# A change to a kernel

A Trainium2 kernel in raw Bass. Each change is traced through the code before it is run; then its result is given, and at the end why.

## The inputs

From the reference program:

~~~python
D_MODEL = 2048
BATCH = 1
SEQ = 512
DEPTH = 1
CONV_GROUPS = 8
CONV_WIDTH = D_MODEL // 2
CONV_K = 3
SGU_GROUPS = 8
SGU_WIDTH = D_MODEL // 2
SGU_GROUP_DIM = SGU_WIDTH // SGU_GROUPS
CHUNK = 128
N_BRANCH = 2
BRANCH_WIDTH = CONV_WIDTH
D_IN = 3 * CONV_WIDTH + 2 * SGU_WIDTH + N_BRANCH * D_MODEL
N_EXPERT_GROUPS = 4
EXPERTS_PER_GROUP = 8
N_EXPERTS = N_EXPERT_GROUPS * EXPERTS_PER_GROUP
TOP_K = 2
D_EXPERT = D_MODEL // 4
MOE_BLOCK = 128
EPS = 1e-6
kernel_name = "hybrid_conv_sgu_hmoe_block"
_drawn_inputs = setup_inputs
def setup_inputs(seed: int = 0) -> dict:
    key = jax.random.key(seed)
    ks = jax.random.split(key, 24)
    def nrm(k, shape, scale):
        return jax.random.normal(k, shape, jnp.float32) * scale
    d = D_MODEL
    return {
        "x": nrm(ks[0], (BATCH, SEQ, d), 1.0),
        "norm1_g": 1.0 + nrm(ks[1], (DEPTH, d), 0.02),
        "w_in": nrm(ks[2], (DEPTH, d, D_IN), d ** -0.5),
        "b_gate": nrm(ks[3], (DEPTH, N_BRANCH * d), 0.02),
        "conv_w": nrm(ks[4], (DEPTH, CONV_K, CONV_WIDTH), CONV_K ** -0.5),
        "ln_v_g": 1.0 + nrm(ks[5], (DEPTH, SGU_WIDTH), 0.02),
        "ln_v_b": nrm(ks[6], (DEPTH, SGU_WIDTH), 0.02),
        "sgu_w": nrm(ks[7], (DEPTH, SGU_GROUPS, CHUNK, CHUNK), CHUNK ** -0.5),
        "sgu_b": 1.0 + nrm(ks[8], (DEPTH, SGU_GROUPS, CHUNK), 0.02),
        "w_branch": nrm(ks[9], (DEPTH, N_BRANCH, BRANCH_WIDTH, d), BRANCH_WIDTH ** -0.5),
        "w_out": nrm(ks[10], (DEPTH, d, d), d ** -0.5),
        "norm2_g": 1.0 + nrm(ks[11], (DEPTH, d), 0.02),
        "router_g": nrm(ks[12], (DEPTH, d, N_EXPERT_GROUPS), d ** -0.5),
        "router_g_b": nrm(ks[13], (DEPTH, N_EXPERT_GROUPS), 0.01),
        "router_e": nrm(ks[14], (DEPTH, d, N_EXPERTS), d ** -0.5),
        "router_e_b": nrm(ks[15], (DEPTH, N_EXPERTS), 0.01),
        "w_gate": nrm(ks[16], (DEPTH, N_EXPERTS, d, D_EXPERT), d ** -0.5),
        "w_up": nrm(ks[17], (DEPTH, N_EXPERTS, d, D_EXPERT), d ** -0.5),
        "w_down": nrm(ks[18], (DEPTH, N_EXPERTS, D_EXPERT, d), D_EXPERT ** -0.5),
        "final_g": 1.0 + nrm(ks[19], (d,), 0.02),
    }
def setup_inputs(seed=0):
    import zlib
    import numpy as np
    out = dict(_drawn_inputs(seed))
    spreads = {}
    factors = {'b_gate': 3.573,
     'ln_v_g': 18.981,
     'ln_v_b': 21.524,
     'sgu_b': 14.431,
     'router_g_b': 17.749,
     'router_e_b': 22.021,
     'final_g': 8.479,
     'norm2_g': 4.738}
    for name, (base, spread) in spreads.items():
        noise = np.random.default_rng([zlib.crc32(name.encode()), seed]).standard_normal(out[name].shape)
        drawn = base * np.exp(spread * noise) if base else spread * noise
        out[name] = __import__('jax').numpy.asarray(drawn.astype(out[name].dtype))
    for name, factor in factors.items():
        out[name] = (out[name] * factor).astype(out[name].dtype)
    return out
~~~

## The kernel

This version passes the check below. Parts that the changes do not touch are left out, as marked.

~~~python
from contextlib import ExitStack
import concourse.bass as bass
from concourse import mybir
P = 128
F32 = mybir.dt.float32
F32R = mybir.dt.float32r
BF16 = mybir.dt.bfloat16
I32 = mybir.dt.int32
ALU = mybir.AluOpType
ACT = mybir.ActivationFunctionType
AX = mybir.AxisListType.X
EPS = 1e-6
CB = 512
CK = 2
RAW_SLOTS = 4
SPLIT_SLOTS = 2
EK = 4
CAP = 64
MAX_OVER = 16
RING = 8
def hybrid_block(nc, x, norm1_g, mixer_w, b_gate, conv_w, ln_v_g, ln_v_b, sgu_w, sgu_b,
                 norm2_g, router_w, router_b, expert_w, final_g, consts, out):
    _, N, D = x.shape
    W = ln_v_g.shape[1]
    G = sgu_w.shape[1]
    KT, NT, WT = D // P, N // P, W // P
    KC, WC = KT // CK, WT // CK
    DB, WB = D // CB, W // CB
    MB = CB // P
    assert NT == 4 and MB == 4 and sgu_w.shape[2] == P
    EG = 4
    E = router_w.shape[2] - EG
    EPG = E // EG
    PAIRS = E // 2
    assert CAP + (P // E) * 2 * CAP >= N and 2 * N // (CAP + 1) < MAX_OVER
    KX = D // (EK * P)
    DX = D // CB
# ... lines 38 to 40 left out
    x_v = x[0].rearrange("(m p) d -> p m d", p=P)
# ... lines 42 to 45 left out
    Q_MERGE = Q_U + WB * KC
    Q_OUT = Q_MERGE + DB * 2 * (KC + WC)
    Q_END = Q_OUT + DB * KC
    with ExitStack() as ctx:
        def sb(name, shape, dt=F32):
            return ctx.enter_context(nc.sbuf_tensor(name, shape, dt))
        def sem(name):
            return ctx.enter_context(nc.semaphore(name))
        const = sb("const", [P, consts.shape[1]])
        ident, wide = const[:, 0:P], const[:, P:5 * P]
        iota_c = const[:, 5 * P:5 * P + CAP]
        iota_u = const[:, 5 * P + CAP:5 * P + CAP + MAX_OVER]
        desc_g = const[:, 5 * P + CAP + MAX_OVER:5 * P + CAP + MAX_OVER + EG]
        desc_e = const[:, 5 * P + CAP + MAX_OVER + EG:5 * P + CAP + MAX_OVER + EG + EPG]
        constb = sb("constb", [P, 4, P], BF16)
        before, ones, cand_e, cand_r = (constb[:, k] for k in range(4))
        pos = sb("pos", [P, NT, E])
        w32 = sb("w32", [P, NT, E])
        pc, wc = sb("pc", [P, NT, 2]), sb("wc", [P, NT, 2])
        wsl = sb("wsl", [P, 1])
        over_n, over_e = sb("over_n", [1, 1], I32), sb("over_e", [1, MAX_OVER], I32)
# ... lines 67 to 73 stand in the diff
        bnst = sb("bnst", [P, NT, 2, 6])
        bnag = sb("bnag", [P, NT, 2])
        BASE = 24544
        assert nc.sbuf_base <= BASE, nc.sbuf_base
        def at(name, shape, dt, kib):
            return nc.alloc_sbuf_tensor_at(name, shape, dt, offset=BASE + int(kib * 1024))
        xh, xl = at("xh", [P, KT, N], F32R, 0), at("xl", [P, KT, N], F32R, 32)
        mh, ml = at("mh", [P, KT, N], F32R, 0), at("ml", [P, KT, N], F32R, 32)
        yah, yal = at("yah", [P, WT, N], F32R, 64), at("yal", [P, WT, N], F32R, 80)
        ybh, ybl = at("ybh", [P, WT, N], F32R, 96), at("ybl", [P, WT, N], F32R, 112)
        xnat = at("xnat", [P, NT, D], F32, 64)
        g1bc = at("g1bc", [P, D], F32, 96)
        wsraw = at("wsraw", [P, G, P], F32, 104)
        cbuf = at("cbuf", [P, MB, N], F32, 96)
        xc = at("xc", [P, MB, N + 2], F32, 104)
        lng, lnb = at("lng", [P, W], F32, 116), at("lnb", [P, W], F32, 120)
        h = at("h", [P, NT, D], F32, 64)
        v = at("v", [P, NT, W], F32, 128)
        wst = at("wst", [P, G, P], F32, 144)
        sgub = at("sgub", [P, G, P], F32, 148)
        mx = at("mx", [P, MB, N], F32, 152)
        mrg = at("mrg", [P, KT, N], F32, 128)
        raw = at("raw", [P, RAW_SLOTS, CK, CB], F32, 160)
        wh = at("wh", [P, SPLIT_SLOTS, CK, CB], F32R, 176)
        wl = at("wl", [P, SPLIT_SLOTS, CK, CB], F32R, 184)
# ... lines 99 to 105 stand in the diff
        hh, sl = at("hh", [P, CB], F32, 56), at("sl", [P, CB], F32, 58)
        ht = at("ht", [P, EK, P], F32, 60)
        selb = at("selb", [P, NT, P], BF16, 62)
        self_ = at("self_", [P, NT, P], F32, 160)
        selt = at("selt", [P, NT, P], F32R, 162)
        yh, yl = at("yh", [P, 2, CB], F32R, 164), at("yl", [P, 2, CB], F32R, 168)
        fgbc = at("fgbc", [P, D], F32, 176)
        place = [192 * 1024]
        def rt(name, shape, dt=F32):
            t = nc.alloc_sbuf_tensor_at(name, shape, dt, offset=BASE + place[0])
            n = 4 if dt == F32 else 2
            for k in shape[1:]:
# ... lines 118 to 131 left out
        m32b = rt("m32b", [P, NT, E], BF16)
        msum = rt("msum", [P, E])
        m128 = rt("m128", [P, E, P // E], BF16)
# ... lines 135 to 138 left out
        unit_ohb = rt("unit_ohb", [P, MAX_OVER], BF16)
        over_nf = rt("over_nf", [P, 1])
        ps = ctx.enter_context(nc.psum_tensor("ps", [P, 8, CB], F32))
        x_in = [sem(f"x_in{m}") for m in range(NT)]
        g1_in = sem("g1_in")
        ws_in = sem("ws_in")
        small_in = sem("small_in")
# ... lines 146 to 151 stand in the diff
        hi_done, lo_done, pe_chunk = sem("hi_done"), sem("lo_done"), sem("pe_chunk")
        set_free = [sem("set_free0"), sem("set_free1")]
        v_gelu, v_ready = sem("v_gelu"), sem("v_ready")
        pad_zero = sem("pad_zero")
        ya_ready, yb_ready = sem("ya_ready"), sem("yb_ready")
        mixed_done, u_ready, u_used = sem("mixed_done"), sem("u_ready"), sem("u_used")
# ... lines 158 to 165 stand in the diff
            sem(n) for n in ("mask_ready", "rank_done", "active_ready", "prefix_done", "unit_ready", "table_done",
                             "table_ready"))
        ring_in = [sem(f"ring_in{s}") for s in range(RING)]
        sel_ready, gat_done, xg_done, seltr_done, selt_done = (
            sem(n) for n in ("sel_ready", "gat_done", "xg_done", "seltr_done", "selt_done"))
        used, silu_done, h_done, htr_done, ht_ready = (
            sem(n) for n in ("used", "silu_done", "h_done", "htr_done", "ht_ready"))
        yh_done, y_split, cb_done, add_done, moe_done = (
            sem(n) for n in ("yh_done", "y_split", "cb_done", "add_done", "moe_done"))
        out_ready = sem("out_ready")
        dve_step = sem("dve_step")
        stored = sem("stored")
        CREDITS = ((set_free[0], 1), (set_free[1], 1), (u_used, 1), (mrg_sum, 1), (sg_ready, 1), (h_ready[0], 1),
                   (h_ready[1], 1), (xg_done, 2), (y_split, 2), (add_done, NT), (cb_done, 5), (h_done, 1))
# ... lines 180 to 182 left out
        def _(sp):
            for m in range(NT):
                sp.dma_start(xnat[:, m], x_v[:, m]).then_inc(x_in[m], 16)
                if m == 0:
                    sp.dma_start(g1bc[:], norm1_g.partition_broadcast(P).rearrange("p o d -> p (o d)")).then_inc(g1_in, 16)
            def chunk(q, s):
                sp.dma_start(raw[:, s], mixer_w[bass.ds(q, 1)].rearrange("o p f -> (o p) f")).then_inc(raw_in[s], 16)
            for s in range(RAW_SLOTS):
                chunk(s, s)
            with sp.Fori(1, Q_OUT // RAW_SLOTS) as i:
# ... lines 193 to 200 stand in the diff
                    chunk(i * RAW_SLOTS + s, s)
            def expert_chunk(q, s):
# ... lines 203 to 210 stand in the diff
                for c in (2 * (i - lead), 2 * (i - lead) + 1):
                    expert_chunk((c % 2) * LX + c // 2, c)
            with sp.Fori(tail, Q_END // RAW_SLOTS) as i:
                out_chunks(i)
            sp.wait_ge(pe_chunk, Q_END)
            sp.dma_start(g2bc[:], norm2_g.partition_broadcast(P).rearrange("p o d -> p (o d)")).then_inc(g2_in, 16)
            def unit_chunks(u, first, last, expert):
                for c in range(first, last):
                    sp.wait_ge(used, u * USED + (c // 2 - RING // 2 + 1))
                    expert_chunk(expert(c % 2) * LX + c // 2, c % RING)
            with sp.Fori(0, PAIRS - 1) as u:
                unit_chunks(u, RING, 2 * LX, lambda ab: u * 2 + ab)
                unit_chunks(u + 1, 0, RING, lambda ab: u * 2 + (2 + ab))
            for c in range(RING, 2 * LX):
                sp.wait_ge(used, (PAIRS - 1) * USED + c // 2 - RING // 2 + 1)
                expert_chunk((E - 2 + c % 2) * LX + c // 2, c % RING)
            sp.wait_ge(sel_ready, 1)
            sp.dma_start(fgbc[:], final_g.partition_broadcast(P).rearrange("p o d -> p (o d)")).then_inc(fg_in, 16)
            sp.wait_ge(table_ready, 1)
            n_over = sp.value_load(over_n[0:1, 0:1], min_val=0, max_val=MAX_OVER - 1)
            with sp.Fori(0, MAX_OVER - 1) as i:
                with sp.If(i < n_over):
                    e = sp.value_load(over_e[0:1, bass.ds(i, 1)], min_val=0, max_val=E - 1)
                    for l in range(LX):
                        sp.wait_ge(used, (i + PAIRS) * USED + (l - RING // 2 + 1))
                        expert_chunk(e * LX + l, 2 * l % RING)
            for m in range(NT):
                sp.wait_ge(out_ready, m + 1)
                sp.dma_start(out_v[:, m], h[:, m]).then_inc(stored, 16)
            sp.wait_ge(stored, 16 * NT)
        @block.gpsimd
        def _(pool):
            pool.wait_ge(ws_in, 16)
            nc.gpsimd.affine_select(out=wsraw[:], in_=wsraw[:], compare_op=ALU.is_ge, fill=0.0, base=0,
                                    pattern=[[0, G], [-1, P]], channel_multiplier=1).then_inc(ws_masked, 1)
            with pool.Fori(0, Q_END // RAW_SLOTS) as i:
                for c in range(RAW_SLOTS):
                    pool.wait_ge(hi_done, i * RAW_SLOTS + c + 1)
# ... lines 249 to 280 stand in the diff
                else:
                    use = q // RAW_SLOTS + c // RAW_SLOTS + 1
                act.wait_ge(raw_in[c % RAW_SLOTS], use * 16)
                if not isinstance(q, int) or q + c >= SPLIT_SLOTS:
                    act.wait_ge(pe_chunk, q + c - SPLIT_SLOTS + 1)
                nc.scalar.activation(wh[:, c % SPLIT_SLOTS], raw[:, c % RAW_SLOTS], ACT.Copy).then_inc(hi_done, 1)
            def hi_at(i, q0, per, c):
# ... lines 288 to 294 stand in the diff
                    hi(Q_V + i * KC, 2 + c)
                for m in range(MB):
# ... lines 297 to 303 stand in the diff
            with act.Fori(0, WB) as i:
                for c in range(KC):
                    hi_at(i, Q_U, KC, 2 + c)
                act.wait_ge(pe_chunk, i * KC + Q_U + KC)
                act.wait_ge(u_used, i + 1)
                for m in range(MB):
                    nc.scalar.activation(sg[:, m], ps[:, m], ACT.Gelu_apprx_tanh).then_inc(u_ready, 1)
            with act.Fori(0, DB) as i:
                for r in range(2):
# ... lines 313 to 315 left out
                    act.wait_ge(pe_chunk, i * 2 * (KC + WC) + (Q_MERGE + q + KC))
# ... lines 317 to 321 left out
                    for m in range(MB):
                        nc.scalar.activation(sg[:, m], ps[:, m], ACT.Sigmoid,
                                             bias=bgate[:, bass.ds(i * MB + r * KT + m, 1)]).then_inc(sg_ready, 1)
                    for c in range(WC):
                        hi_at(i, Q_MERGE, 2 * (KC + WC), q + KC + 2 + c)
            with act.Fori(0, DB - 1) as i:
                for c in range(KC):
# ... lines 329 to 345 stand in the diff
                for kc in range(KT // 4):
                    t = m * (KT // 4) + kc
                    act.wait_ge(xt_done, t + 1)
                    if m >= 2:
# ... lines 350 to 357 stand in the diff
            nc.scalar.activation(eexp[:], esh[:], ACT.Exp).then_inc(eexp_ready, 1)
            def gathered(u, p):
                for kc in range(KT // 4):
                    act.wait_ge(gat_done, u * (KT // 4) + (kc + 1))
                    nc.scalar.activation(xg[p][:, 4 * kc:4 * kc + 4], ps[:, 6 + kc % 2].rearrange("p (k n) -> p k n", k=4),
                                         ACT.Copy).then_inc(xg_done, 1)
# ... lines 364 to 367 left out
            def high_y(u):
                for c in range(DX):
                    act.wait_ge(used, u * USED + (2 * KX + c + 1))
                    act.wait_ge(cb_done, u * 4 * NT + (NT * c - NT + 5 if c else 1))
                    nc.scalar.activation(yh[:, c % 2], ps[:, 2 + c % 2], ACT.Copy).then_inc(yh_done, 1)
# ... lines 373 to 382 left out
            first_products(PAIRS - 2)
            gathered(PAIRS - 1, 1)
            silu(PAIRS - 2)
            high_y(PAIRS - 2)
            silu(PAIRS - 1)
            high_y(PAIRS - 1)
            act.wait_ge(table_ready, 1)
            n_over = act.value_load(over_n[0:1, 0:1], min_val=0, max_val=MAX_OVER - 1)
            with act.Fori(0, MAX_OVER - 1) as i:
                with act.If(i < n_over):
# ... lines 393 to 399 stand in the diff
            for t in range(NT * KT // 4):
                m, kc = t // (KT // 4), t % (KT // 4)
                pe.wait_ge(xn_ready, m + 1)
                if t >= 4:
                    pe.wait_ge(tr_lo, t - 3)
                for j in range(4):
                    k = 4 * kc + j
                    last = nc.tensor.transpose(ps[:, 4 + t % 4, j * P:(j + 1) * P], xnat[:, m, k * P:(k + 1) * P], ident)
                last.then_inc(tr_done, 1)
            pe.wait_ge(ws_masked, 1)
            pe.wait_ge(sq_done, NT)
# ... lines 411 to 414 left out
            pe.wait_ge(tr_lo, NT * KT // 4)
            def channel_block(ah, al, kts, base, q):
                for c in range(kts // CK):
# ... lines 418 to 427 left out
                    last.then_inc(pe_chunk, 1)
            def token_block(ah, al, base, q, ready=None):
                for c in range(KC):
# ... lines 431 to 442 left out
                    last.then_inc(pe_chunk, 1)
# ... lines 444 to 477 left out
            with pe.Fori(0, DB // 2) as i:
                for s in range(2):
                    if s == 0:
                        pe.wait_ge(sg_ready, 2 * MB * DB + 1)
                    else:
                        pe.wait_ge(set_free[1], 2 * WB + 2 * DB + 1)
                    pe.wait_ge(h_ready[s], i * NT + 1)
                    token_block(mh, ml, 4 * s, i * 2 * KC + (Q_OUT + s * KC), ready=m_ready)
            for m in range(NT):
                for kc in range(KT // 4):
                    t = m * (KT // 4) + kc
                    pe.wait_ge(xn2_ready, m + 1)
                    if t >= 4:
                        pe.wait_ge(xt_ready, t - 3)
                    else:
                        pe.wait_ge(h_ready[1], NT * (DB // 2) + 1)
                    for j in range(4):
                        k = 4 * kc + j
# ... lines 496 to 502 stand in the diff
                    last = nc.tensor.matmul(ps[:, m, 0:EG + E], xt[:, m % 2, k], rw[:, k], start=(k == 0), stop=(k == KT - 1))
                last.then_inc(logit_done, 1)
            pe.wait_ge(constb_ready, 1)
            pe.wait_ge(mask_ready, 1)
            pe.wait_ge(xt_ready, NT * KT // 4)
            for n in range(NT):
                for b in range(n + 1):
                    nc.tensor.matmul(ps[:, 4, n * E:(n + 1) * E], before if b == n else ones, m32b[:, b],
# ... lines 511 to 520 left out
            def gather(u, first, last_kc):
                for kc in range(first, last_kc):
                    pe.wait_ge(sel_ready, u + 1)
                    pe.wait_ge(xg_done, u * (KT // 4) + (kc + 1))
# ... lines 525 to 531 left out
            def added(u):
                pe.wait_ge(add_done, u * (DX * NT) + NT)
# ... lines 534 to 543 left out
            def gate_up(u, p, l, pair=True):
# ... lines 545 to 547 left out
                kc = l // 2
# ... lines 549 to 565 left out
            def down(u, c, pair=True):
# ... lines 567 to 570 left out
                pe.wait_ge(y_split, u * DX + (c + 1))
# ... lines 572 to 580 left out
            def combine(u, c):
                pe.wait_ge(y_split, u * DX + (c + 3))
                for n in range(NT):
                    pe.wait_ge(add_done, u * (DX * NT) + (c * NT + n + 1))
                    nc.tensor.matmul(ps[:, 4 + n], selt[:, n], yh[:, c % 2], start=True, stop=False)
                    nc.tensor.matmul(ps[:, 4 + n], selt[:, n], yl[:, c % 2], start=False, stop=True).then_inc(cb_done, 1)
            def back(u, gathered, pair=True):
# ... lines 588 to 590 left out
                for c in range(1, DX):
                    down(u, c, pair)
                    combine(u, c - 1)
                combine(u, DX - 1)
            def pair_unit(u, p, more):
                gate_up(u, p, 0)
                turn_selection(u)
                gate_up(u, p, 1)
                for l in range(2, 2 * KX):
                    gate_up(u, p, l)
                    if more and l < 2 + KT // 4:
                        pe.wait_ge(selt_done, u + 1)
# ... lines 603 to 611 stand in the diff
                for p in range(2):
                    pair_unit(w * 2 + p, p, more=True)
            pair_unit(PAIRS - 2, 0, more=True)
            pair_unit(PAIRS - 1, 1, more=False)
            n_over = pe.value_load(over_n[0:1, 0:1], min_val=0, max_val=MAX_OVER - 1)
            with pe.Fori(0, MAX_OVER - 1) as i:
                with pe.If(i < n_over):
                    u = i + PAIRS
                    added(u)
                    gather(u, 0, KT // 4)
                    turn_selection(u)
                    for l in range(2 * KX):
                        gate_up(u, 0, l, pair=False)
                    turn_hidden(u)
                    back(u, u + 1, pair=False)
        @block.vector
# ... lines 628 to 660 stand in the diff
            for m in range(NT):
                dve.wait_ge(v_gelu, NT * (WB - 1) + m + 1)
                for b in range(WB):
                    last = nc.vector.bn_stats(bnst[:, m, b], v[:, m, b * CB:(b + 1) * CB])
# ... lines 665 to 671 stand in the diff
                link(nc.vector.tensor_tensor(v[:, m], v[:, m], lng[:], ALU.mult))
                nc.vector.tensor_tensor(v[:, m], v[:, m], lnb[:], ALU.add).then_inc(v_ready, 1)
            nc.vector.memset(xc[:, :, 0:2], 0.0).then_inc(pad_zero, 1)
            def chain_in(i, per, base):
                local = [0]
                def chain(ins):
                    local[0] += 1
                    ins.then_inc(dve_step, 1)
                    dve.wait_ge(dve_step, i * per + (base + local[0]))
                return chain
            CONV_STEPS = 4
            with dve.Fori(0, WB) as i:
                chain = chain_in(i, CONV_STEPS, step[0])
                q = i * 3 * KC + Q_CONV
                dve.wait_ge(pe_chunk, q + KC)
# ... lines 687 to 690 left out
                dve.wait_ge(pe_chunk, q + 2 * KC)
# ... lines 692 to 705 left out
                dve.wait_ge(pe_chunk, q + 3 * KC)
# ... lines 707 to 716 left out
            SGU_STEPS = 1
            with dve.Fori(0, WB) as i:
                chain = chain_in(i, SGU_STEPS, step[0])
# ... lines 720 to 727 left out
                nc.vector.tensor_tensor(mx[:], mx[:], sg[:], ALU.mult).then_inc(u_used, 1)
# ... lines 729 to 735 left out
            def merge(i, r):
                mine = bass.ds(i * MB, MB)
                dve.wait_ge(pe_chunk, i * 2 * (KC + WC) + (Q_MERGE + (r + 1) * (KC + WC)))
                dve.wait_ge(sg_ready, i * 2 * MB + (MB * (r + 1) + 1))
                if r == 0:
                    nc.vector.tensor_tensor(mrg[:, mine], ps[:, 4:8], sg[:], ALU.mult).then_inc(set_free[1], 1)
                else:
                    nc.vector.tensor_tensor(sg[:], ps[:, 4:8], sg[:], ALU.mult).then_inc(set_free[1], 1)
                    dve.wait_ge(set_free[1], i * 2 + (2 * WB + 3))
                    nc.vector.tensor_tensor(mrg[:, mine], mrg[:, mine], sg[:], ALU.add).then_inc(mrg_sum, 1)
                    dve.wait_ge(mrg_sum, i + 2)
            def split_merged(first, last):
                for k in range(first, last):
                    link(nc.vector.tensor_copy(mh[:, k], mrg[:, k]))
                    nc.vector.tensor_tensor(ml[:, k], mrg[:, k], mh[:, k].bitcast(F32), ALU.subtract).then_inc(m_ready, 1)
            with dve.Fori(0, DB - 1) as i:
                for r in range(2):
                    merge(i, r)
            merge(DB - 1, 0)
            dve.wait_ge(pe_chunk, Q_OUT - WC)
# ... lines 756 to 781 stand in the diff
                last = nc.vector.tensor_tensor(lg[:, m], ps[:, m, 0:EG + E], rb[:], ALU.add)
            link(last)
            def wide_n(ap, k):
                return ap.to_broadcast([P, NT, k])
            def top(dst, code, best):
                link(nc.vector.tensor_reduce(best[:], code[:], AX, ALU.max))
                link(nc.vector.tensor_tensor(dst[:], code[:], wide_n(best[:], code.shape[2]), ALU.is_equal))
            gl = lg[:, :, 0:EG]
            link(nc.vector.tensor_reduce(gmax[:], gl, AX, ALU.max))
            nc.vector.tensor_tensor(gsh[:], gl, wide_n(gmax[:], EG), ALU.subtract).then_inc(gsh_ready, 1)
            dve.wait_ge(gsh_ready, 1)
            link(nc.vector.scalar_tensor_tensor(out=gcode[:], in0=gsh[:], scalar=0.0, in1=desc_g.unsqueeze(1).to_broadcast([P, NT, EG]),
                                                op0=ALU.is_ge, op1=ALU.mult))
# ... lines 795 to 799 left out
            nc.vector.tensor_tensor(esh[:], esel[:], wide_n(emax[:], EPG), ALU.subtract).then_inc(esh_ready, 1)
# ... lines 801 to 825 left out
            nc.vector.tensor_copy(m128[:], msum[:].unsqueeze(2).to_broadcast([P, E, P // E])).then_inc(mask_ready, 1)
# ... lines 827 to 842 left out
            def select(link_):
                link_(nc.vector.tensor_tensor(self_[:].rearrange("p n (h c) -> p n h c", h=2),
                                              iota_c.unsqueeze(1).unsqueeze(1).to_broadcast([P, NT, 2, CAP]),
                                              pc[:].unsqueeze(3).to_broadcast([P, NT, 2, CAP]), ALU.is_equal))
                nc.vector.tensor_copy(selb[:], self_[:]).then_inc(sel_ready, 1)
            def take_selection(u):
# ... lines 849 to 851 left out
                nc.vector.tensor_copy(wsl[CAP:], ps[CAP:, 7, 1:2]).then_inc(selt_done, 1)
            def hidden(u):
# ... lines 854 to 856 left out
                nc.vector.scalar_tensor_tensor(out=hh[:], in0=ps[:, 1], scalar=wsl[:], in1=sl[:], op0=ALU.mult,
                                               op1=ALU.mult).then_inc(h_done, 1)
# ... lines 859 to 861 left out
            def low_y(u, c):
                dve.wait_ge(yh_done, u * DX + (c + 1))
                nc.vector.tensor_tensor(yl[:, c % 2], ps[:, 2 + c % 2], yh[:, c % 2].bitcast(F32), ALU.subtract
                                        ).then_inc(y_split, 1)
            def add(u, c):
                for n in range(NT):
                    dve.wait_ge(cb_done, u * (DX * NT) + (c * NT + n + 6))
                    hs = h[:, n, c * CB:(c + 1) * CB]
                    nc.vector.tensor_tensor(hs, hs, ps[:, 4 + n], ALU.add).then_inc(add_done, 1)
            def back(u):
                hidden(u)
                take_hidden(u)
                low_y(u, 0)
                for c in range(1, DX):
                    low_y(u, c)
                    add(u, c - 1)
                add(u, DX - 1)
            nc.vector.tensor_copy(pc[:], pos[:, :, 0:2])
            link(nc.vector.tensor_copy(wc[:], w32[:, :, 0:2]))
            select(link)
            SEL_STEPS = 2
            with dve.Fori(0, PAIRS - 1) as u:
                chain = chain_in(u, SEL_STEPS, step[0])
                take_selection(u)
                nc.vector.tensor_copy(pc[:], pos[:, :, bass.ds(u * 2 + 2, 2)])
                chain(nc.vector.tensor_copy(wc[:], w32[:, :, bass.ds(u * 2 + 2, 2)]))
# ... lines 888 to 930 stand in the diff
    import numpy as np
    D, W = w_in.shape[0], w_branch.shape[1]
    blocks = []
    for i in range(W // CB):
        blocks.append((w_in, 4 * W + i * CB))
    for i in range(W // CB):
        blocks += [(w_in, b * W + i * CB) for b in (0, 2, 1)]
    for i in range(W // CB):
        blocks.append((w_in, 3 * W + i * CB))
    for i in range(D // CB):
        for r in range(w_branch.shape[0]):
            blocks += [(w_in, 5 * W + r * D + i * CB), (w_branch[r], i * CB)]
    for i in range(D // CB):
        blocks.append((w_out, i * CB))
# ... lines 945 to 952 left out
def expert_stream(w_gate, w_up, w_down):
    import numpy as np
    E, D, F = w_gate.shape
    KC, DC = D // (EK * P), D // CB
# ... lines 957 to 971 left out
def kernel(x, norm1_g, w_in, b_gate, conv_w, ln_v_g, ln_v_b, sgu_w, sgu_b, w_branch, w_out,
# ... lines 973 to 978 left out
    D = x.shape[2]
# ... lines 980 to 1003 left out
~~~

## The check

Each version is built for the chip and then run in the instruction-level simulator with its race detector on. The run must end, and the outputs must be finite and agree with the reference within bounds. A version can fail by a data race, a semaphore race, a deadlock, NaN or inf, wrong values, a read of memory that it has not written, or a refusal by the build. The simulator fills memory that was never written with NaN and refuses most reads of bytes that still belong to an earlier tile.

## Change 1, to the kernel above

~~~diff
--- before.py
+++ after.py
@@ -67,7 +67,8 @@
         over_r = sb("over_r", [P, MAX_OVER])
         bgate = sb("bgate", [P, 2 * KT])
         convw = sb("convw", [P, 3, WT])
-        sumsq = sb("sumsq", [P, NT])
+        sumsq, sumsq2 = sb("sumsq", [P, NT]), sb("sumsq2", [P, NT])
+        warm = sb("warm", [P, 4])
         rstd = sb("rstd", [P, NT])
         var = sb("var", [P, NT])
         rvar = sb("rvar", [P, NT])
@@ -99,7 +100,7 @@
         sg = at("sg", [P, MB, N], F32, 192)
         ring = [at(f"ring{s}", [P, EK, CB], F32, 96 + 8 * s) for s in range(RING)]
         xn = at("xn", [P, NT, D], F32, 160)
-        g2bc = at("g2bc", [P, D], F32, 56)
+        g2bc = at("g2bc", [P, D], F32, 40)
         xb = at("xb", [P, 3, NT, D], BF16, 0)
         xt = at("xt", [P, 2, KT, P], F32, 48)
         xg = [at("xg0", [P, KT, P], F32, 48), at("xg1", [P, KT, P], F32, 184)]
@@ -146,6 +147,7 @@
         h_in = sem("h_in")
         raw_in = [sem(f"raw_in{s}") for s in range(RAW_SLOTS)]
         const_in, router_in, constb_ready = sem("const_in"), sem("router_in"), sem("constb_ready")
+        warm_ready = sem("warm_ready")
         sq_done, rvar_ready, root_done, xn_ready = sem("sq_done"), sem("rvar_ready"), sem("root_done"), sem("xn_ready")
         tr_done, tr_hi, tr_lo = sem("tr_done"), sem("tr_hi"), sem("tr_lo")
         ws_masked, wst_tr, wst_ready = sem("ws_masked"), sem("wst_tr"), sem("wst_ready")
@@ -158,8 +160,8 @@
         sg_ready, mrg_sum = sem("sg_ready"), sem("mrg_sum")
         m_ready, h_ready = sem("m_ready"), [sem("h_ready0"), sem("h_ready1")]
         g2_in, fg_in = sem("g2_in"), sem("fg_in")
-        xn2_ready, xb0_ready, xt_done, xt_ready, xb1_ready, xr_done = (
-            sem(n) for n in ("xn2_ready", "xb0_ready", "xt_done", "xt_ready", "xb1_ready", "xr_done"))
+        xn2_ready, xb0_ready, xt_done, xt_ready, xb1_ready, xb2_ready, xr_done = (
+            sem(n) for n in ("xn2_ready", "xb0_ready", "xt_done", "xt_ready", "xb1_ready", "xb2_ready", "xr_done"))
         logit_done, gsh_ready, gexp_ready, esh_ready, eexp_ready = (
             sem(n) for n in ("logit_done", "gsh_ready", "gexp_ready", "esh_ready", "eexp_ready"))
         mask_ready, rank_done, active_ready, prefix_done, unit_ready, table_done, table_ready = (
@@ -193,8 +195,6 @@
                 for s in range(RAW_SLOTS):
                     sp.wait_ge(lo_done, i * RAW_SLOTS + (s - RAW_SLOTS + 1))
                     chunk(i * RAW_SLOTS + s, s)
-            sp.wait_ge(pe_chunk, Q_OUT)
-            sp.dma_start(h[:], x_v).then_inc(h_in, 16)
             def out_chunks(i):
                 for s in range(RAW_SLOTS):
                     sp.wait_ge(lo_done, i * RAW_SLOTS + (s - RAW_SLOTS + 1))
@@ -203,8 +203,12 @@
                 sp.dma_start(ring[s][:].rearrange("p j n -> p (j n)"),
                              expert_w[bass.ds(q, 1)].rearrange("o p f -> (o p) f")).then_inc(ring_in[s], 16)
             lead, tail = Q_OUT // RAW_SLOTS + 2, Q_END // RAW_SLOTS - 2
-            with sp.Fori(Q_OUT // RAW_SLOTS, lead) as i:
-                out_chunks(i)
+            out_chunks(Q_OUT // RAW_SLOTS)
+            sp.wait_ge(pe_chunk, Q_OUT)
+            for m in range(NT):
+                sp.dma_start(h[:, m], x_v[:, m]).then_inc(h_in, 16)
+                if m == NT // 2 - 1:
+                    out_chunks(Q_OUT // RAW_SLOTS + 1)
             sp.wait_ge(m_ready, KT)
             for i in range(lead, tail):
                 out_chunks(i)
@@ -249,32 +253,29 @@
                     s = c % SPLIT_SLOTS
                     nc.gpsimd.tensor_tensor(wl[:, s], raw[:, c], wh[:, s].bitcast(F32), ALU.subtract).then_inc(lo_done, 1)
             for m in range(NT):
-                pool.wait_ge(xn2_ready, m + 1)
-                nc.gpsimd.tensor_copy(xb[:, 0, m], xn[:, m]).then_inc(xb0_ready, 1)
+                pool.wait_ge(xb1_ready, m + 1)
+                nc.gpsimd.tensor_tensor(xb[:, 2, m], xn[:, m], xb[:, 1, m], ALU.subtract).then_inc(xb2_ready, 1)
         @block.scalar
         def _(act):
             act.dma_start(const[:], consts).then_inc(const_in, 16)
             act.dma_start(wsraw[:], sgu_w[0].rearrange("g t s -> t g s")).then_inc(ws_in, 16)
-            act.dma_start(bgate[:], b_gate).then_inc(small_in, 16)
-            act.dma_start(convw[:], conv_w).then_inc(small_in, 16)
-            act.dma_start(lng[:], ln_v_g.partition_broadcast(P).rearrange("p o d -> p (o d)")).then_inc(small_in, 16)
-            act.dma_start(lnb[:], ln_v_b.partition_broadcast(P).rearrange("p o d -> p (o d)")).then_inc(small_in, 16)
-            act.dma_start(sgub[:], sgu_b.partition_broadcast(P).rearrange("p o g t -> p (o g) t")).then_inc(small_in, 16)
-            def root(n):
+            def preload(func, k):
+                act.wait_ge(warm_ready, 1)
+                nc.scalar.activation(warm[:, k:k + 1], warm[:, 0:1], func)
+            def square(m, cols, acc, n):
+                if n > 1:
+                    act.wait_ge(sq_done, n - 1)
+                nc.scalar.activation(ps[:, 0:4].rearrange("p a b -> p (a b)")[:, 0:cols.shape[1]], cols, ACT.Square,
+                                     accum_out=acc[:, m:m + 1]).then_inc(sq_done, 1)
+            def root(m, n):
                 act.wait_ge(rvar_ready, n)
-                nc.scalar.activation(rstd[:], rvar[:], ACT.Sqrt).then_inc(root_done, 1)
-            for m in range(NT):
-                act.wait_ge(x_in[m], 16)
-                if m >= 1:
-                    act.wait_ge(sq_done, m)
-                nc.scalar.activation(ps[:, 0:4].rearrange("p a b -> p (a b)"), xnat[:, m], ACT.Square,
-                                     accum_out=sumsq[:, m:m + 1]).then_inc(sq_done, 1)
-            root(1)
-            for t in range(NT * KT // 4):
-                m, kc = t // (KT // 4), t % (KT // 4)
-                act.wait_ge(tr_done, t + 1)
-                nc.scalar.activation(xh[:, 4 * kc:4 * kc + 4, m * P:(m + 1) * P],
-                                     ps[:, 4 + t % 4].rearrange("p (k n) -> p k n", k=4), ACT.Copy).then_inc(tr_hi, 1)
+                nc.scalar.activation(rstd[:, m], rvar[:, m], ACT.Sqrt).then_inc(root_done, 1)
+            def turned(m):
+                for kc in range(KT // 4):
+                    t = m * (KT // 4) + kc
+                    act.wait_ge(tr_done, t + 1)
+                    nc.scalar.activation(xh[:, 4 * kc:4 * kc + 4, m * P:(m + 1) * P],
+                                         ps[:, 4 + t % 4].rearrange("p (k n) -> p k n", k=4), ACT.Copy).then_inc(tr_hi, 1)
             def hi(q, c):
                 if isinstance(q, int):
                     use = (q + c) // RAW_SLOTS + 1
@@ -288,7 +289,21 @@
                 act.wait_ge(raw_in[c % RAW_SLOTS], i * (16 * per // RAW_SLOTS) + 16 * ((q0 + c) // RAW_SLOTS + 1))
                 act.wait_ge(pe_chunk, i * per + (q0 + c - SPLIT_SLOTS + 1))
                 nc.scalar.activation(wh[:, c % SPLIT_SLOTS], raw[:, c % RAW_SLOTS], ACT.Copy).then_inc(hi_done, 1)
+            preload(ACT.Sqrt, 1)
+            for m in range(NT):
+                act.wait_ge(x_in[m], 16)
+                square(m, xnat[:, m], sumsq, m + 1)
+                root(slice(m, m + 1), m + 1)
+                if m == NT - 1:
+                    act.dma_start(bgate[:], b_gate).then_inc(small_in, 16)
+                    act.dma_start(convw[:], conv_w).then_inc(small_in, 16)
+                    act.dma_start(lng[:], ln_v_g.partition_broadcast(P).rearrange("p o d -> p (o d)")).then_inc(small_in, 16)
+                    act.dma_start(lnb[:], ln_v_b.partition_broadcast(P).rearrange("p o d -> p (o d)")).then_inc(small_in, 16)
+                    act.dma_start(sgub[:], sgu_b.partition_broadcast(P).rearrange("p o g t -> p (o g) t")).then_inc(small_in, 16)
+                if m >= 1:
+                    turned(m - 1)
             hi(0, 0)
+            turned(NT - 1)
             hi(0, 1)
             for i in range(WB):
                 for c in range(KC):
@@ -297,7 +312,7 @@
                     act.wait_ge(pe_chunk, Q_V + (i + 1) * KC)
                     nc.scalar.activation(v[:, m, i * CB:(i + 1) * CB], ps[:, 4 * i + m], ACT.Gelu_apprx_tanh
                                          ).then_inc(v_gelu, 1)
-            root(2)
+            root(slice(0, NT), NT + 1)
             with act.Fori(0, WB) as i:
                 for c in range(3 * KC):
                     hi_at(i, Q_CONV, 3 * KC, 2 + c)
@@ -329,17 +344,16 @@
                     hi_at(i, Q_OUT, KC, 2 + c)
             for c in range(2, KC):
                 hi(Q_OUT + (DB - 1) * KC, c)
-            def squares(free, n):
-                for m in range(NT):
-                    free(m)
-                    nc.scalar.activation(ps[:, 0:4].rearrange("p a b -> p (a b)"), h[:, m], ACT.Square,
-                                         accum_out=sumsq[:, m:m + 1]).then_inc(sq_done, 1)
-                    act.wait_ge(sq_done, n * NT + m + 1)
-                root(n + 2)
-            def mixer_ready(m):
-                act.wait_ge(h_ready[0], NT * DB // 2 + 1)
+            preload(ACT.Sqrt, 2)
+            for m in range(NT):
+                act.wait_ge(h_ready[1], NT * (DB // 2 - 1) + 1)
+                act.wait_ge(h_ready[0], NT * (DB // 2) + 1)
+                square(m, h[:, m, 0:D - CB], sumsq, NT + m + 1)
+            for m in range(NT):
                 act.wait_ge(h_ready[1], NT * (DB // 2 - 1) + m + 2)
-            squares(mixer_ready, 1)
+                square(m, h[:, m, D - CB:D], sumsq2, 2 * NT + m + 1)
+            for m in range(NT):
+                root(slice(m, m + 1), NT + 1 + m + 1)
             act.dma_start(rw[:], router_w).then_inc(router_in, 16)
             act.dma_start(rb[:], router_b.partition_broadcast(P).rearrange("p o d -> p (o d)")).then_inc(router_in, 16)
             for m in range(NT):
@@ -350,8 +364,8 @@
                         act.wait_ge(logit_done, m - 1)
                     nc.scalar.activation(xt[:, m % 2, 4 * kc:4 * kc + 4], ps[:, 4 + t % 4].rearrange("p (k n) -> p k n", k=4),
                                          ACT.Copy).then_inc(xt_ready, 1)
-                act.wait_ge(xr_done, 2 * m + 1)
-                nc.scalar.activation(xb[:, 1, m], xn[:, m], ACT.Copy).then_inc(xb1_ready, 1)
+                nc.scalar.activation(xb[:, 0, m], xn[:, m], ACT.Copy).then_inc(xb0_ready, 1)
+            preload(ACT.Exp, 3)
             act.wait_ge(gsh_ready, 1)
             nc.scalar.activation(gexp[:], gsh[:], ACT.Exp).then_inc(gexp_ready, 1)
             act.wait_ge(esh_ready, 1)
@@ -393,7 +407,10 @@
                     gathered(i + PAIRS, 0)
                     silu(i + PAIRS)
                     high_y(i + PAIRS)
-            squares(lambda m: act.wait_ge(moe_done, 1), 2)
+            act.wait_ge(moe_done, 1)
+            for m in range(NT):
+                square(m, h[:, m], sumsq, 3 * NT + m + 1)
+                root(slice(m, m + 1), 2 * NT + 1 + m + 1)
         @block.tensor
         def _(pe):
             pe.wait_ge(const_in, 16)
@@ -496,7 +513,7 @@
                         last = nc.tensor.transpose(ps[:, 4 + t % 4, j * P:(j + 1) * P], xn[:, m, k * P:(k + 1) * P], ident)
                     last.then_inc(xt_done, 1)
                 pe.wait_ge(router_in, 32)
-                pe.wait_ge(sq_done, 2 * NT)
+                pe.wait_ge(sq_done, 3 * NT)
                 for k in range(KT):
                     if k % 4 == 0:
                         pe.wait_ge(xt_ready, m * (KT // 4) + k // 4 + 1)
@@ -603,9 +620,9 @@
                         gather(u + 1, l - 2, l - 1)
                 turn_hidden(u)
                 back(u, u + 2 if more else u + 1)
-            pe.wait_ge(xr_done, 2 * NT)
             pe.wait_ge(xb0_ready, NT)
             pe.wait_ge(xb1_ready, NT)
+            pe.wait_ge(xb2_ready, NT)
             pe.wait_ge(table_ready, 1)
             gather(0, 0, KT // 4)
             with pe.Fori(0, PAIRS // 2 - 1) as w:
@@ -628,33 +645,41 @@
         def _(dve):
             for s, credit in CREDITS:
                 dve.sem_inc(s, credit)
+            nc.vector.memset(warm[:], 1.0).then_inc(warm_ready, 1)
             step = [0]
             def link(ins):
                 step[0] += 1
                 ins.then_inc(dve_step, 1)
                 dve.wait_ge(dve_step, step[0])
-            def finish_root(n):
-                nc.vector.reciprocal(rvar[:], var[:]).then_inc(rvar_ready, 1)
+            def finish_root(m, n, link=link):
+                nc.vector.reciprocal(rvar[:, m], var[:, m]).then_inc(rvar_ready, 1)
                 dve.wait_ge(root_done, n)
-                link(nc.vector.tensor_tensor(rvar[:], rstd[:], rstd[:], ALU.mult))
-                link(nc.vector.tensor_tensor(rvar[:], rvar[:], var[:], ALU.mult))
-                link(nc.vector.tensor_scalar(rvar[:], rvar[:], -0.5, 1.5, ALU.mult, ALU.add))
-                link(nc.vector.tensor_tensor(rstd[:], rstd[:], rvar[:], ALU.mult))
+                link(nc.vector.tensor_tensor(rvar[:, m], rstd[:, m], rstd[:, m], ALU.mult))
+                link(nc.vector.tensor_tensor(rvar[:, m], rvar[:, m], var[:, m], ALU.mult))
+                link(nc.vector.tensor_scalar(rvar[:, m], rvar[:, m], -0.5, 1.5, ALU.mult, ALU.add))
+                link(nc.vector.tensor_tensor(rstd[:, m], rstd[:, m], rvar[:, m], ALU.mult))
+            def norm(m, squares_done, n, link=link):
+                m = slice(m, m + 1)
+                dve.wait_ge(sq_done, squares_done)
+                link(nc.vector.tensor_scalar(var[:, m], sumsq[:, m], 1.0 / D, EPS, ALU.mult, ALU.add))
+                finish_root(m, n, link)
+            def turned_low(m):
+                for kc in range(KT // 4):
+                    t = m * (KT // 4) + kc
+                    dve.wait_ge(tr_hi, t + 1)
+                    dst = slice(4 * kc, 4 * kc + 4), slice(m * P, (m + 1) * P)
+                    nc.vector.tensor_tensor(xl[:, dst[0], dst[1]], ps[:, 4 + t % 4].rearrange("p (k n) -> p k n", k=4),
+                                            xh[:, dst[0], dst[1]].bitcast(F32), ALU.subtract).then_inc(tr_lo, 1)
             dve.wait_ge(const_in, 16)
             nc.vector.tensor_copy(constb[:].rearrange("p a b -> p (a b)"), wide).then_inc(constb_ready, 1)
-            dve.wait_ge(sq_done, NT)
-            link(nc.vector.tensor_scalar(var[:], sumsq[:], 1.0 / D, EPS, ALU.mult, ALU.add))
-            finish_root(1)
-            dve.wait_ge(g1_in, 16)
-            for m in range(NT):
+            for m in range(NT):
+                norm(m, m + 1, m + 1)
+                dve.wait_ge(g1_in, 16)
                 nc.vector.scalar_tensor_tensor(out=xnat[:, m], in0=xnat[:, m], scalar=rstd[:, m:m + 1], in1=g1bc[:],
                                                op0=ALU.mult, op1=ALU.mult).then_inc(xn_ready, 1)
-            for t in range(NT * KT // 4):
-                m, kc = t // (KT // 4), t % (KT // 4)
-                dve.wait_ge(tr_hi, t + 1)
-                dst = slice(4 * kc, 4 * kc + 4), slice(m * P, (m + 1) * P)
-                nc.vector.tensor_tensor(xl[:, dst[0], dst[1]], ps[:, 4 + t % 4].rearrange("p (k n) -> p k n", k=4),
-                                        xh[:, dst[0], dst[1]].bitcast(F32), ALU.subtract).then_inc(tr_lo, 1)
+                if m >= 1:
+                    turned_low(m - 1)
+            turned_low(NT - 1)
             dve.wait_ge(wst_tr, 1)
             nc.vector.tensor_copy(wst[:].rearrange("p g t -> p (g t)"), ps[:, 0:2].rearrange("p a b -> p (a b)")
                                   ).then_inc(wst_ready, 1)
@@ -665,7 +690,7 @@
                 link(last)
                 link(nc.vector.bn_aggr(bnag[:, m], bnst[:, m].rearrange("p a b -> p (a b)")))
             link(nc.vector.tensor_scalar(var[:], bnag[:, :, 1:2].rearrange("p m o -> p (m o)"), EPS, None, ALU.add))
-            finish_root(2)
+            finish_root(slice(0, NT), NT + 1)
             dve.wait_ge(small_in, 16 * N_SMALL)
             for m in range(NT):
                 link(nc.vector.tensor_scalar(v[:, m], v[:, m], bnag[:, m, 0:1], rstd[:, m:m + 1], ALU.subtract, ALU.mult))
@@ -756,26 +781,26 @@
             split_merged(0, KT - MB)
             merge(DB - 1, 1)
             split_merged(KT - MB, KT)
-            dve.wait_ge(h_in, 16)
+            dve.wait_ge(h_in, 16 * NT)
             with dve.Fori(0, DB // 2) as i:
                 for s in range(2):
                     dve.wait_ge(pe_chunk, i * 2 * KC + (Q_OUT + (s + 1) * KC))
                     for m in range(NT):
                         hs = h[:, m, bass.ds(i * 2 * CB + s * CB, CB)]
                         nc.vector.tensor_tensor(hs, hs, ps[:, 4 * s + m], ALU.add).then_inc(h_ready[s], 1)
-            dve.wait_ge(sq_done, 2 * NT)
-            link(nc.vector.tensor_scalar(var[:], sumsq[:], 1.0 / D, EPS, ALU.mult, ALU.add))
-            finish_root(3)
             dve.wait_ge(g2_in, 16)
             for m in range(NT):
+                dve.wait_ge(sq_done, 2 * NT + m + 1)
+                link(nc.vector.tensor_tensor(sumsq[:, m:m + 1], sumsq[:, m:m + 1], sumsq2[:, m:m + 1], ALU.add))
+                norm(m, 2 * NT + m + 1, NT + 1 + m + 1)
                 nc.vector.scalar_tensor_tensor(out=xn[:, m], in0=h[:, m], scalar=rstd[:, m:m + 1], in1=g2bc[:],
                                                op0=ALU.mult, op1=ALU.mult).then_inc(xn2_ready, 1)
             for m in range(NT):
                 dve.wait_ge(xb0_ready, m + 1)
                 dve.wait_ge(xt_done, (m + 1) * (KT // 4))
                 nc.vector.tensor_tensor(xn[:, m], xn[:, m], xb[:, 0, m], ALU.subtract).then_inc(xr_done, 1)
-                dve.wait_ge(xb1_ready, m + 1)
-                nc.vector.tensor_tensor(xb[:, 2, m], xn[:, m], xb[:, 1, m], ALU.subtract).then_inc(xr_done, 1)
+                dve.wait_ge(xr_done, m + 1)
+                nc.vector.tensor_copy(xb[:, 1, m], xn[:, m]).then_inc(xb1_ready, 1)
             dve.wait_ge(router_in, 32)
             dve.wait_ge(logit_done, NT)
             for m in range(NT):
@@ -888,43 +913,37 @@
                 select(chain)
                 back(u)
             step[0] += (PAIRS - 1) * SEL_STEPS
+            def select_over(i, chain):
+                e = dve.value_load(over_e[0:1, bass.ds(i, 1)], min_val=0, max_val=E - 1)
+                for n in range(NT):
+                    nc.vector.tensor_scalar(wc[:, n], w32[:, n, bass.ds(e, 1)].to_broadcast([P, 2]), 0.0, None, ALU.add)
+                    last = nc.vector.tensor_scalar(pc[:, n, 0:1], pos[:, n, bass.ds(e, 1)],
+                                                   over_r[:, bass.ds(i, 1)], None, ALU.subtract)
+                chain(last)
+                chain(nc.vector.tensor_scalar(pc[:, :, 1:2], pc[:, :, 0:1], -float(CAP), None, ALU.add))
+                select(chain)
             take_selection(PAIRS - 1)
+            select_over(0, link)
             back(PAIRS - 1)
-            dve.wait_ge(add_done, PAIRS * DX * NT + NT)
             n_over = dve.value_load(over_n[0:1, 0:1], min_val=0, max_val=MAX_OVER - 1)
             OVER_STEPS = 3
             with dve.Fori(0, MAX_OVER - 1) as i:
                 with dve.If(i < n_over):
                     u = i + PAIRS
-                    chain = chain_in(i, OVER_STEPS, step[0])
-                    e = dve.value_load(over_e[0:1, bass.ds(i, 1)], min_val=0, max_val=E - 1)
-                    for n in range(NT):
-                        nc.vector.tensor_scalar(wc[:, n], w32[:, n, bass.ds(e, 1)].to_broadcast([P, 2]), 0.0, None, ALU.add)
-                        last = nc.vector.tensor_scalar(pc[:, n, 0:1], pos[:, n, bass.ds(e, 1)],
-                                                       over_r[:, bass.ds(i, 1)], None, ALU.subtract)
-                    chain(last)
-                    chain(nc.vector.tensor_scalar(pc[:, :, 1:2], pc[:, :, 0:1], -float(CAP), None, ALU.add))
-                    select(chain)
                     take_selection(u)
+                    select_over(i + 1, chain_in(i, OVER_STEPS, step[0]))
                     back(u)
             dve.wait_ge(add_done, n_over * (DX * NT) + (PAIRS * DX * NT + NT))
             nc.vector.memset(prefix[:], 0.0).then_inc(moe_done, 1)
             step_end = sem("step_end")
-            dve.wait_ge(sq_done, 3 * NT)
-            nc.vector.tensor_scalar(var[:], sumsq[:], 1.0 / D, EPS, ALU.mult, ALU.add).then_inc(step_end, 1)
-            dve.wait_ge(step_end, 1)
-            nc.vector.reciprocal(rvar[:], var[:]).then_inc(rvar_ready, 1)
-            dve.wait_ge(root_done, 4)
-            nc.vector.tensor_tensor(rvar[:], rstd[:], rstd[:], ALU.mult).then_inc(step_end, 1)
-            dve.wait_ge(step_end, 2)
-            nc.vector.tensor_tensor(rvar[:], rvar[:], var[:], ALU.mult).then_inc(step_end, 1)
-            dve.wait_ge(step_end, 3)
-            nc.vector.tensor_scalar(rvar[:], rvar[:], -0.5, 1.5, ALU.mult, ALU.add).then_inc(step_end, 1)
-            dve.wait_ge(step_end, 4)
-            nc.vector.tensor_tensor(rstd[:], rstd[:], rvar[:], ALU.mult).then_inc(step_end, 1)
-            dve.wait_ge(step_end, 5)
             dve.wait_ge(fg_in, 16)
-            for m in range(NT):
+            end_steps = [0]
+            def end_link(ins):
+                end_steps[0] += 1
+                ins.then_inc(step_end, 1)
+                dve.wait_ge(step_end, end_steps[0])
+            for m in range(NT):
+                norm(m, 3 * NT + m + 1, 2 * NT + 1 + m + 1, end_link)
                 nc.vector.scalar_tensor_tensor(out=h[:, m], in0=h[:, m], scalar=rstd[:, m:m + 1], in1=fgbc[:],
                                                op0=ALU.mult, op1=ALU.mult).then_inc(out_ready, 1)
 def mixer_stream(w_in, w_branch, w_out):
~~~

### Trace

1. Hunks in order.
 - sumsq2 [P,4] and warm [P,4] added in SBUF.
 - g2bc moves from 56 to 40 KiB.
 - Semaphores warm_ready and xb2_ready added.
 - SP: the h load becomes four DMAs on h_in, interleaved with `out_chunks`.
 - Pool: no longer writes xb[:,0]; writes xb[:,2] from xn and xb[:,1].
 - ACT: preloads; `square` and `root` per m; `turned` per m; small loads later; second norm in two square rounds; xb[:,0] written here, xb[:,1] no longer.
 - PE: sq_done wait 3*NT; xr_done wait replaced by one on xb2_ready.
 - DVE: per-m norms; h_in 64; xb[:,1] written here; `select_over` one unit ahead; the add_done wait removed.

2. Counts of sq_done. Round one gives 4. Round two gives 4 (`NT + m + 1`) and 4 (`2 * NT + m + 1`), total 12. The end gives 13..16 (`3 * NT + m + 1`). PE waits 12 before logits go into banks 0-3, after all squares. `square` waits n-1 each time. Consistent.

3. rvar_ready and root_done. Round one uses 1..4, the LayerNorm `NT + 1` = 5, round two `NT + 1 + m + 1` = 6..9, the end `2 * NT + 1 + m + 1` = 10..13. ACT and DVE name the same numbers. No cycle in round one: for m=1, DVE waits sq_done 2 and root_done 2, and ACT issues both before `turned(0)`. DVE then does `turned_low(0)`, which frees PE's `tr_lo` waits. For m=3, `turned(2)` precedes `hi(0, 0)`, which needs only raw_in[0]. Closed.

4. Does the first part of round two read finished sums? Columns 0:1536 are blocks 0, 1, 2. Block 2 is i=1, s=0: h_ready[0] must be 1+8 = 9, and `NT * (DB // 2) + 1` is 9. Block 1 is i=0, s=1: h_ready[1] must be 5, and the wait is 5. The scratch is banks 0-2, whose last adds are the h_ready[0] ones. The last block waits 4+m+2 = 6+m, which is credit 1, four adds, and m+1 adds. It writes bank 0, while DVE may read bank 4+m. No collision. DVE adds sumsq2 after sq_done 9+m, and `link` orders the in-place add before `norm`.

5. SP. Four h DMAs, 64 in total, and DVE waits `16 * NT`. They write 64..96 KiB, over yah and yal, after pe_chunk Q_OUT. `out_chunks(Q_OUT // RAW_SLOTS)` now precedes that wait; it needs lo_done up to Q_OUT, which the merge supplies. The second group needs the first output chunks to advance. Those need mh and ml, and h_ready only at its credit of 1, so no dependence on the h loads. Closed.

6. Does g2bc at 40..48 KiB collide? xb is 3*4*2048*2 bytes = 48 KiB from 0; xb[:,2,m] begins at 32+4m, so m=2 and 3 overlay g2bc. Pool writes those after xb1_ready 3 and 4. DVE's four reads of g2bc precede all its xb[:,1] copies in its FIFO, and the copies wait on DVE's own xr_done. Closed. The old place overlaid xt[:,1] (56..64), and the move fits the removal of ACT's xr_done wait. xb[:,0] by ACT covers 0..16, xb[:,1] by DVE 16..32, both clear of g2bc.

7. The residual split. ACT copies xn[:,m] into xb[:,0,m] and increments xb0_ready. DVE waits for that and for xt_done (m+1)*4, overwrites xn[:,m], waits xr_done m+1, copies to xb[:,1,m], and increments xb1_ready. Pool waits `xb1_ready, m + 1` and reads xn[:,m] and xb[:,1,m]. The operands are SBUF, so legal on Pool. Production is ordered.

8. Who may overwrite xn while Pool still reads it? xn spans 160..192 KiB, xn[:,m] at 160+8m. Aliases are self_ (160..162), selt (162..164), yh, yl, fgbc and xg1. The completion of Pool's reads is told only by `.then_inc(xb2_ready, 1)`. The name xb2_ready is created by this change, so no untouched left-out line waits for it; its only wait is PE's `pe.wait_ge(xb2_ready, NT)`, right before `gather(0, 0, KT // 4)`. Pool has nothing after that loop.
 - selt, yh, yl and xg1 are filled from products that PE makes after that wait, so they are ordered.
 - fgbc follows SP's late `used` waits, also downstream.
 - self_ is not. DVE does `tensor_copy(pc...)`, `link(tensor_copy(wc...))`, then `select(link)`, whose first instruction writes self_[:], 4*128*4 = 2048 bytes at 160 KiB. That is the first 2 KiB of xn[:,0]. Can it be downstream of PE's xb2 wait? `gather` itself waits `sel_ready, u + 1`, and sel_ready 1 comes from this same `select`. So the gather cannot order it.

9. Could an earlier PE signal carry it? DVE waits logit_done, and for rank, prefix and table results, which PE produces before the xb2 wait in its stream. ACT's eexp and gexp do not depend on Pool either. Pool's loop publishes nothing else. In the previous code DVE waited on xb1_ready for ACT's read of xn and did the last subtraction itself, so its own later `link` waits protected self_. The new last reader is on another engine and DVE never hears of it. Pool's read of xn[:,0] against DVE's write of self_ has no path. On timing, Pool reads xn[:,0] early and much router work lies between, so values may well be right; that is not ordering.

10. `select_over(0, link)` before `back(PAIRS - 1)`. It runs after `take_selection(PAIRS - 1)`, as pair selection does. It makes three links, matching OVER_STEPS = 3 in the loop; sel_ready runs one unit ahead. over_e index i+1 reaches at most 15 of 16. Whether unused entries of over_e stay within E-1 is decided in left-out lines. The table is behind table_ready, which PE passed before the unit products that DVE consumed.

11. warm is memset before warm_ready, and each preload waits for it and writes columns 1..3 while reading column 0. N_SMALL still counts five loads. Nothing there.

12. Ranking: the missing order between Pool's read of xn[:,0] and DVE's first write of self_ exists on every schedule and comes before any possible trouble with spare over_e entries. The forecast is a data race reported in SBUF at 160 KiB; finite, correct values would otherwise be likely.

Verdict before the run: it fails with a data race (chance of passing: 14 in 100).

### Result

The version failed with a data race.

~~~text
RaceCondition: Single-core race (core 0)
WRITE(self__92) without proper synchronization with prior op READ(xn_82) which is Pool instruction #267, but this WRITE is only synchronized with Pool instructions through #266.
Prior Instruction I-766 :  PL TensorTensor wait:S[xb1_ready]>=1 out=[dt.bfloat16@xb_84_set+16384:[[24576, 128], [1, 2048]]] in=[dt.float32@xn_82_set:[[8192, 128], [1, 2048]], dt.bfloat16@xb_84_set+8192:[[24576, 128], [1, 2048]]] op=AluOpType.subtract  update:S[xb2_ready]++1
Current Instruction I-7655 : DVE TensorTensor wait:S[dve_step]>=126 out=[dt.float32@self__92_set:[[512, 128], [1, 512]]] in=[dt.float32@const_set+640:[[732, 128], [0, 4], [0, 2], [1, 64]], dt.float32@pc_set:[[8, 128], [1, 8], [0, 64]]] op=AluOpType.is_equal  update:S[dve_step]++1
~~~

## Trying a fix

Step 8 found this fault: Pool #267 (I-766) is the xb2_ready subtraction reading xn[:,0]; DVE I-7655 is select's first write of self_, synchronized only through #266. DVE needs its own wait on xb2_ready before that select; a count of NT covers every xn row.

~~~diff
--- before.py
+++ after.py
@@ -904,4 +904,5 @@
             nc.vector.tensor_copy(pc[:], pos[:, :, 0:2])
             link(nc.vector.tensor_copy(wc[:], w32[:, :, 0:2]))
+            dve.wait_ge(xb2_ready, NT)
             select(link)
             SEL_STEPS = 2
~~~

The wait puts all four Pool reads of xn before the first write of self_ and before everything DVE does later. It cannot close a cycle: Pool needs only xb1_ready 1 to 4, which DVE has issued by then, and NT increments are all there are. The remaining risk is a second fault that the race hid, chiefly in select_over, whose load of over_e beyond the used entries rests on left-out lines. Chance of passing: 85 in 100.

The patched version passed the check.

The run confirms that the wait orders Pool's reads before the first fill of self_, and that `select_over` and the other hunks bring no further fault that the check sees; the patched version was not run on a chip. The patch cures the fault. Only xn[:, 0] shares bytes with self_, so a count of 1 would close this pair; NT gives up overlap of `select` with Pool's later subtractions. Each part of the change stays.

## Why change 1 failed

The rule is that a buffer may be overwritten only after its last reader has completed, on whichever engine that reader runs. It comes from the message, and the Trainium skill's overview agrees: engines are independent, and unsynchronised access to one memory is a real hazard.

In the passing kernel DVE did the last subtraction itself and waited for the other readers of xn. The chip has no ordering here either; with much router work between, damage there is unproved.

The trace in hindsight. The forecast was right. Step 8 decided it, and step 9 looked for an earlier signal. Its claim that no path exists follows from printed lines: the semaphore is new, so no untouched line names it, and after PE's wait on it come the wait on `table_ready` and the gather, which first waits on `sel_ready`, so PE signals nothing between that wait and the first `select`.

One slip in step 4: "DVE may read bank 4+m". Once h_ready[1] has reached 6+m, the add on bank 4+m is complete, so DVE may be reading a later bank; still no collision with bank 0.

Step 10's doubt about spare over_e entries rests on left-out lines. The patched version keeps those lines and passed the simulator, which says nothing of a chip.

To carry over. When a change moves the last read of a buffer to another engine, list every buffer placed on the same bytes and find, for the first writer of each, a wait that depends on the new reader's completion. A wait on a third engine serves only if something that engine signals after it reaches the writer before the write.
